# A change to a kernel

A Trainium2 kernel in Tile. Each change is traced through the code before it is run; then its result is given, and at the end why.

## The inputs

From the reference program:

~~~python
D_MODEL = 1024
BATCH = 1
SEQ = 512
DEPTH = 2
HEAD_DIM = 64
A_GROUPS = 4
A_WIDTH = A_GROUPS * HEAD_DIM
A_CHUNK = 128
B_HEADS = 4
B_WIDTH = B_HEADS * HEAD_DIM
RET_CHUNK = 128
ROPE_BASE = 10000.0
C_HEADS = 8
C_KV_HEADS = 2
C_WIDTH = C_HEADS * HEAD_DIM
C_KV_WIDTH = C_KV_HEADS * HEAD_DIM
CMP_BLOCK = 32
CMP_STRIDE = 16
SEL_BLOCK = 64
N_SEL = 8
WINDOW = 512
Q_BLOCK = 128
D_MIX = A_WIDTH + B_WIDTH + C_WIDTH
IN_COLS = 2 * A_WIDTH + 4 * B_WIDTH + C_WIDTH + 6 * C_KV_WIDTH + 3 * C_HEADS
D_FF = 2816
CONV_WIDTH = 3
DN_ALPHA = (2 * DEPTH) ** 0.25
DN_BETA = (8 * DEPTH) ** -0.25
LN_EPS = 1e-5
NEG = -1e30
BIG = 1e30
kernel_name = 'hymba_style_gmlp_retnet_nsa_deepnorm_block'
_first_inputs = setup_inputs
_narrow_inputs = setup_inputs
~~~

The reference program's inputs, by name, type and shape:

~~~text
x: float32 [1, 512, 1024]
c: float32 [1, 1024]
w_ada: float32 [2, 1024, 6144]
b_ada: float32 [2, 6144]
w_in: float32 [2, 1024, 2840]
a_ln_g: float32 [2, 4, 64]
a_ln_b: float32 [2, 4, 64]
a_ws: float32 [2, 4, 128, 128]
a_bs: float32 [2, 4, 128]
b_gn_g: float32 [2, 4, 64]
b_gn_b: float32 [2, 4, 64]
c_pos_k: float32 [2, 32, 64]
c_w1_k: float32 [2, 2048, 64]
c_w2_k: float32 [2, 64, 64]
c_pos_v: float32 [2, 32, 64]
c_w1_v: float32 [2, 2048, 64]
c_w2_v: float32 [2, 64, 64]
w_out: float32 [2, 1024, 1024]
ln1_g: float32 [2, 1024]
ln1_b: float32 [2, 1024]
w_up: float32 [2, 1024, 5632]
conv_w: float32 [2, 3, 5632]
conv_b: float32 [2, 5632]
w_down: float32 [2, 2816, 1024]
ln2_g: float32 [2, 1024]
ln2_b: float32 [2, 1024]
~~~

## The kernel

This version passes the check below. Parts that the changes do not touch are left out, as marked.

~~~python
import math
from contextlib import ExitStack
import numpy as np
import concourse.bass as bass
import concourse.tile as tile
from concourse import mybir
from concourse._compat import with_exitstack
F32 = mybir.dt.float32
F32R = mybir.dt.float32r
BF16 = mybir.dt.bfloat16
AF = mybir.ActivationFunctionType
OP = mybir.AluOpType
AX = mybir.AxisListType
P = 128
S = 512
D = 1024
NT = S // P
KD = D // P
L = 2
HD = 64
IN_COLS = 2840
DFF = 2816
NFF = DFF // P
EPS = 1e-5
ALPHA = (2 * L) ** 0.25
NEG = -1e30
NCMP = 31
PB = 6
C_ZA, C_QB, C_KB, C_VB, C_GB = 0, 512, 768, 1024, 1280
C_QC, C_KCM, C_VCM, C_KSL, C_VSL, C_KWN, C_VWN = 1536, 2048, 2176, 2304, 2432, 2560, 2688
_TABS = [("ident", P), ("cs", NT * 64), ("zx", 8), ("cdec", 2),
         ("m01", 32), ("gmask", P), ("vm", 2), ("cmask", P), ("mcmp", S)]
TAB = {}
# ... lines 34 to 37 left out
NTAB = _o
UNDO = [float(np.exp(-P * np.log1p(-np.exp2(-5.0 - h)))) for h in range(4)]
KTAB = TAB["cmask"][0]
def _tables():
    t = np.zeros((P, NTAB), np.float32)
    def put(name, a):
        a0, a1 = TAB[name]
        t[:, a0:a1] = np.asarray(a, np.float32).reshape(P, a1 - a0)
# ... lines 46 to 70 left out
class Weights:
    AHEAD = 2
    def __init__(self, nc, pool, jobs):
        self.nc, self.pool, self.jobs = nc, pool, jobs
        self.i = 0
        self.raw = {}
        self.parts = {}
        self.slots = {}
    def load(self, i):
        if i >= len(self.jobs) or i in self.raw or i in self.parts:
            return
        t = self.pool.tile([P, 1024], F32, tag="wraw", name="wraw", bufs=3)
        for view, src in self.jobs[i][2]:
            self.nc.sync.dma_start(view(t), src)
        self.raw[i] = t
    def split(self, i):
        if i >= len(self.jobs) or i in self.parts:
            return
        key, n, srcs = self.jobs[i]
# ... lines 90 to 94 left out
        if key in self.slots:
            hi, lo = self.slots[key]()
        else:
            hi = self.pool.tile([P, 1024], F32R, tag="whi", name="whi", bufs=3)
            lo = self.pool.tile([P, 1024], F32R, tag="wlo", name="wlo", bufs=3)
# ... lines 100 to 106 left out
        self.parts[i] = (hi, lo)
    def next(self, key, ahead=AHEAD, loads=3):
        i = self.i
        assert self.jobs[i][0] == key, (self.jobs[i][0], key)
        self.i += 1
        self.split(i)
        r = self.parts.pop(i)
        self.parts[i] = None
        raw = r.__class__ is not tuple
        for j in range(i + 1, i + 1 + ahead):
            if j < len(self.jobs) and self.jobs[j][1] != "raw":
                for j2 in range(i + 1, j):
                    self.load(j2)
                self.split(j)
        for j in range(i + 1, i + 1 + loads - raw):
            self.load(j)
        return r
@with_exitstack
def tile_trunk(ctx, tc, I, tab, out, dbg=None, layers=L):
    nc = tc.nc
    V, A, G, T = nc.vector, nc.scalar, nc.gpsimd, nc.tensor
    const = ctx.enter_context(tc.tile_pool(name="const", bufs=1))
    wpool = ctx.enter_context(tc.tile_pool(name="w", bufs=2))
    pool = ctx.enter_context(tc.tile_pool(name="sb", bufs=1))
    psum = ctx.enter_context(tc.tile_pool(name="ps", bufs=8, space=bass.MemoryType.PSUM))
    def ps():
        return psum.tile([P, 512], F32, tag="ps", name="ps")
    def t2(dt=F32):
        return pool.tile([P, 512], dt, tag="t2", name="t2", bufs=4)
    def m4(name):
        return pool.tile([P, 1024], F32, tag="m4", name=name, bufs=5)
    def big(name, dt=F32):
        return pool.tile([P, 13 * P], dt, tag="big", name=name, bufs=4)
    def pt(dt=F32):
        return pool.tile([P, 512], dt, tag="p", name="pt", bufs=PB)
    def hA(name, dt=F32R):
        return pool.tile([P, 4, 512], dt, tag="hA", name=name, bufs=4)
    def hB(name, dt=F32R):
        return pool.tile([P, 4, 512], dt, tag="hB", name=name, bufs=3)
    def h4(name, dt=F32R):
        return pool.tile([P, 2, 512], dt, tag="h4", name=name, bufs=2)
    def show(name, ap):
        if dbg is not None and name in dbg:
            nc.sync.dma_start(dbg[name], ap)
    def mark(name):
        if dbg is not None and "_mark" in dbg:
            dbg["_mark"](nc, name)
    def sub(o, a, hi):
        V.tensor_tensor(o, a, hi.bitcast(F32), op=OP.subtract)
    jobs = []
    def in_src(l, c0, w):
        return I["w_in"][l].rearrange("(k p) n -> p k n", p=P)[:, :, c0:c0 + w]
    def job_cols(key, l, parts, k0=0, k1=KD):
        tot = sum(w for _, w in parts)
        kk = k1 - k0
        srcs = []
        off = 0
        for c0, w in parts:
            srcs.append((lambda t, off=off, w=w, tot=tot, kk=kk:
                         t[:, :kk * tot].rearrange("p (k n) -> p k n", k=kk)[:, :, off:off + w],
                         in_src(l, c0, w)[:, k0:k1, :]))
            off += w
        jobs.append((key, kk * tot, srcs))
    ADA_RUNS = {0: (0, D), 1: (3 * D, 4 * D), 2: (2 * D, 5 * D)}
    ADA_AT = [n for n in range(4, 60) if n % 8 != 7]
    def ada_jobs(l, bank):
        wa = I["w_ada"][l].rearrange("(p k) n -> p k n", k=KD)
        return [(("ada", l, bank, k, h), "raw", [(lambda t: t[:, :D], wa[:, k, c0:c0 + D])])
                for k in range(KD) for h, c0 in enumerate(ADA_RUNS[bank])] + [None, None]
    def job_tm(key, l, parts):
        for h in range(2):
            job_cols(key + (h,), l, parts, 4 * h, 4 * h + 4)
    def job_rows(key, ap, r0, ncol, c0, nr):
        srcs = [(lambda t: t[:, :nr * ncol].rearrange("p (k n) -> p k n", k=nr),
                 ap[r0:r0 + nr * P, c0:c0 + ncol].rearrange("(k p) n -> p k n", p=P))]
        jobs.append((key, nr * ncol, srcs))
    VGK = ((0, 3), (3, 6), (6, 8))
    for l in range(layers):
# ... lines 185 to 200 left out
        for n in range(32):
            if n % 8 in (0, 2):
                nm, c0 = (("rq", C_QB), ("rk", C_KB), ("rv", C_VB), ("rg", C_GB))[n // 8]
                h = n % 8 // 2
                job_cols((nm, l, h), l, [(c0, 256)], 4 * h, 4 * h + 4)
            if n in ADA_AT and aj:
                j = aj.pop(0)
                if j:
                    jobs.append(j)
        jobs.extend(j for j in aj if j)
        for cc in range(4):
            for h in range(2):
                job_rows(("wo", l, cc, h), I["w_out"][l], 512 * h, 256, cc * 256, 4)
        wu = I["w_up"][l]
        for ct in range(NFF):
            for b in range(2):
                job_rows(("up", l, ct, b), wu, 0, P, b * DFF + ct * P, KD)
        for kk in range(NFF):
            job_rows(("dn", l, kk), I["w_down"][l], kk * P, D, 0, 1)
    ws = Weights(nc, wpool, jobs)
    tb = const.tile([P, KTAB], F32, name="tb")
    nc.sync.dma_start(tb, tab[:, :KTAB])
# ... lines 223 to 225 left out
    def tabv(name):
        a, b = TAB[name]
        return tb[:, a:b]
    ident = tabv("ident")
    cs = tabv("cs").rearrange("p (c s f) -> p c s f", c=NT, s=2)
    identb = const.tile([P, P], BF16, name="identb")
    V.tensor_copy(identb, ident)
    cmaskb = const.tile([P, P], BF16, name="cmaskb")
    V.tensor_copy(cmaskb, tm_)
    mcmpb = const.tile([P, S], BF16, name="mcmpb")
    V.tensor_copy(mcmpb, tm2)
    mhalf = const.tile([P, 16], F32, name="mhalf")
    V.memset(mhalf, -0.5)
    cin = const.tile([P, KD], F32, name="cin")
    nc.sync.dma_start(cin, I["c"].rearrange("b (p k) -> p (b k)", k=KD))
    ce = const.tile([P, KD], F32, name="ce")
    A.activation(ce, cin, AF.Exp, scale=-1.0)
# ... lines 243 to 245 left out
    ones = const.tile([P, 32], F32, name="ones")
    V.memset(ones, 1.0)
    XA = const.tile([P, NT, D], F32, name="xa")
    X = [XA[:, t, :] for t in range(NT)]
    def bcast_row(dst, src):
        nc.sync.dma_start(dst, src[None, :].to_broadcast([P, src.shape[0]]))
    def ada_bank(l, bank):
        pm = ps()
        bt = ada_bias(l, bank)
        for k in range(KD):
            for h in range(2):
                raw = ws.next(("ada", l, bank, k, h))
                for a2 in range(2):
                    a = 2 * h + a2
                    T.matmul(pm[32 * a:32 * a + 32, :], ce[:, k:k + 1].to_broadcast([P, 32]), raw[:, a2 * 512:(a2 + 1) * 512],
                             start=(k == 0), stop=(k == KD - 1), tile_position=(0, 32 * a))
                yield
        yield from ada_finish(l, bank, pm, bt)
    def ada_dve(l, bank):
        accs = []
        bt = ada_bias(l, bank)
        for c0 in ADA_RUNS[bank]:
            acc = m4("acc")
            accs.append(acc)
            for k in range(KD):
                raw = big("araw")[:, :D]
                nc.gpsimd.dma_start(raw, I["w_ada"][l].rearrange("(p k) n -> p k n", k=KD)[:, k, c0:c0 + D])
                if k == 0:
                    V.tensor_scalar(acc, raw, ce[:, 0:1], None, op0=OP.mult)
                else:
                    V.scalar_tensor_tensor(acc, raw, ce[:, k:k + 1], acc, op0=OP.mult, op1=OP.add)
                yield
# ... lines 278 to 283 left out
    def ada_bias(l, bank):
        bt = pool.tile([P, 512], F32, tag="adab", name="adab", bufs=1)
        for a in range(4):
            c0 = ADA_RUNS[bank][a // 2] + 512 * (a % 2)
            nc.gpsimd.dma_start(bt[32 * a:32 * a + 32, :], I["b_ada"][l][None, c0:c0 + 512].to_broadcast([32, 512]))
        return bt
    def ada_finish(l, bank, pm, bt):
        ms = pool.tile([P, 512], F32, tag="modg", name="modg", bufs=1) if bank == 2 else bt
# ... lines 292 to 294 left out
        if bank != 2:
            pc = ps()
            for j in range(4):
                T.transpose(pc[:, j * P:(j + 1) * P], ms[:, j * P:(j + 1) * P], ident)
            res = pool.tile([P, 2, KD], F32, tag="modc", name="modc", bufs=3)
            V.tensor_copy(res.rearrange("p s (a j) -> p (s a) j", j=4),
                          pc.rearrange("p (j s x) -> p s j x", j=4, s=4)[:, :, :, 0])
            V.tensor_scalar(res[:, 1, :], res[:, 1, :], 1.0, None, op0=OP.add)
        ada_out[l, bank] = res
        yield
    ada_out = {}
    UP_HALVES = 1
    IN_HALVES = 2
    LAST = 4
    def ada_ahead(l):
        for bank in range(3):
            yield from ada_dve(l, bank)
    def run(g):
        for _ in g:
            pass
    def params(l):
        rows = t2()[:68, :P]
        for j, nm in enumerate(("ln1_g", "ln1_b", "ln2_g", "ln2_b")):
            nc.sync.dma_start(rows[8 * j:8 * j + 8, :], I[nm][l].rearrange("(k p) -> k p", p=P))
        for j, nm in enumerate(("c_pos_k", "c_pos_v")):
            nc.sync.dma_start(rows[32 + 16 * j:48 + 16 * j, :],
                              I[nm][l].rearrange("(m a) d -> m (a d)", a=2))
        nc.sync.dma_start(rows[64:68, :], I["a_bs"][l])
        cw = t2()[:44, :].rearrange("k (w p) -> k w p", w=4)
        nc.sync.dma_start(cw[:, 0:3, :], I["conv_w"][l].rearrange("w (k p) -> k w p", p=P))
        nc.sync.dma_start(cw[:, 3, :], I["conv_b"][l].rearrange("(k p) -> k p", p=P))
        pp = ps()
        T.transpose(pp[:, 0:68], rows, ident[:68, :68])
        for j in range(4):
            T.transpose(pp[:, 68 + 44 * j:112 + 44 * j], cw[:, j, :], ident[:44, :44])
        cols = pool.tile([P, 244], F32, tag="pcol", name="pcol", bufs=2)
        V.tensor_copy(cols, pp[:, :244])
        return dict(ln1g=cols[:, 0:8], ln1b=cols[:, 8:16], ln2g=cols[:, 16:24], ln2b=cols[:, 24:32],
                    pos=[cols[:, 32:48], cols[:, 48:64]], bs=cols[:, 64:68],
                    cw=cols[:, 68:244].rearrange("p (w k) -> p w k", w=4))
    def affine(mc, g=None, b=None):
        ab = pool.tile([P, 2, KD], F32, tag="ab", name="ab", bufs=1)
        if g is None:
            V.tensor_copy(ab[:, 0, :], mc[:, 1, :])
            V.tensor_copy(ab[:, 1, :], mc[:, 0, :])
        else:
            V.tensor_tensor(ab[:, 0, :], mc[:, 1, :], g, op=OP.mult)
            V.tensor_tensor(ab[:, 1, :], mc[:, 1, :], b, op=OP.mult)
            V.tensor_tensor(ab[:, 1, :], ab[:, 1, :], mc[:, 0, :], op=OP.add)
        return ab
    def to_h(t, src, ab, hh, hl):
        for q in range(2):
            pb = ps()
            for j in range(4):
                c = 4 * q + j
                T.transpose(pb[:, j * P:(j + 1) * P], src[:, c * P:(c + 1) * P], ident)
            h32 = t2()
            for j in range(4):
                c = 4 * q + j
                o, i = h32[:, j * P:(j + 1) * P], pb[:, j * P:(j + 1) * P]
                if j % 2:
                    A.activation(o, i, AF.Identity, bias=ab[:, 1, c:c + 1], scale=ab[:, 0, c:c + 1])
                else:
                    V.tensor_scalar(o, i, ab[:, 0, c:c + 1], ab[:, 1, c:c + 1], op0=OP.mult, op1=OP.add)
            A.copy(hh[q][:, :, t * P:(t + 1) * P], h32.rearrange("p (j n) -> p j n", j=4))
            parts = hl[q] if isinstance(hl[q], tuple) else (hl[q],)
            w = 4 // len(parts)
            for j, part in enumerate(parts):
                sub(part[:, :, t * P:(t + 1) * P],
                    h32.rearrange("p (j n) -> p j n", j=4)[:, w * j:w * j + w],
                    hh[q][:, w * j:w * j + w, t * P:(t + 1) * P])
    def mm3(o, lh, ll, rh, rl, first, last):
        T.matmul(o, lh, rh, start=first, stop=False)
        T.matmul(o, lh, rl, start=False, stop=False)
        T.matmul(o, ll, rh, start=False, stop=last)
    def hpart(h, k):
        t = h[k // 4]
        if isinstance(t, tuple):
            return t[k % 4 // 2][:, k % 2, :]
        return t[:, k % 4, :]
    def norm64(x, gt, bt_):
        xg = x.rearrange("p (n d) -> p n d", d=HD)
        ng = 8
        st = pool.tile([P, 4, ng], F32, tag="nst", name="nst", bufs=2)
        V.reduce_sum(st[:, 0, :], xg, axis=AX.X)
        V.tensor_scalar(st[:, 1, :], st[:, 0, :], -1.0 / HD, None, op0=OP.mult)
        V.tensor_tensor(xg, xg, st[:, 1, :, None].to_broadcast([P, ng, HD]), op=OP.add)
        sq = t2()
        A.activation(sq, x, AF.Square)
        V.reduce_sum(st[:, 2, :], sq.rearrange("p (n d) -> p n d", d=HD), axis=AX.X)
        V.tensor_scalar(st[:, 2, :], st[:, 2, :], 1.0 / HD, EPS, op0=OP.mult, op1=OP.add)
        G.tensor_tensor(st[:, 3, :], st[:, 2, :], mhalf[:, :ng], op=OP.pow)
        V.tensor_tensor(xg, xg, st[:, 3, :, None].to_broadcast([P, ng, HD]), op=OP.mult)
        xn = x.rearrange("p (n f) -> p n f", f=256)
        V.tensor_tensor(xn, xn, gt[:, None, :].to_broadcast([P, 2, 256]), op=OP.mult)
        V.tensor_tensor(xn, xn, bt_[:, None, :].to_broadcast([P, 2, 256]), op=OP.add)
    def compress_load(l):
        w1 = []
        for nm in ("c_w1_k", "c_w1_v"):
            w = big("w1")[:, :1024].rearrange("p (m e) -> p m e", m=16)
            nc.sync.dma_start(w, I[nm][l].rearrange("(m p) e -> p m e", p=P))
            w1.append(w)
        w2 = pool.tile([64, 2, P], F32, tag="cw2", name="cw2", bufs=1)
        nc.sync.dma_start(w2[:, 0, 0:64], I["c_w2_k"][l])
        nc.sync.dma_start(w2[:, 0, 64:128], I["c_w2_k"][l])
        nc.sync.dma_start(w2[:, 1, 0:64], I["c_w2_v"][l])
        return w1, w2
    def compress_in(pk, pos):
        F = big("F")[:, :1024].rearrange("p (h g n m) -> p h g n m", h=2, g=2, n=32)
        for h in range(2):
            for g in range(2):
                for a in range(2):
                    src = pk[64 * g:64 * g + 64, :].rearrange("p (n m a) -> p a n m", n=32, a=2)[:, a]
                    V.tensor_tensor(F[64 * a:64 * a + 64, h, g], src,
                                    pos[64 * a:64 * a + 64, None, 8 * h:8 * h + 8].to_broadcast([64, 32, 8]),
                                    op=OP.add)
        return F
    def compress_mm(F, w1):
        pc = ps()
        for m in range(16):
            h = m // 8
            T.matmul(pc[:64, :62], w1[:, m, :], F[:, h, :, h:h + 31, m % 8], start=(m == 0), stop=(m == 15))
        return pc
    for l in range(layers):
        mark(f"{l}ada")
        if l == 0:
            hh = [hA("hh0"), hA("hh1")]
            hl = [hA("hl0"), hA("hl1")]
        else:
            hh, hl = nxt_h
        def fm(key, o, halves=False):
            wh, wl = ws.next(key)
            for n0, n1 in (((0, 256), (256, 512)) if halves else ((0, 512),)):
                for k in range(KD):
                    c = slice(k * P, (k + 1) * P)
                    mm3(o[:, n0:n1], wh[:, c], wl[:, c], hpart(hh, k)[:, n0:n1], hpart(hl, k)[:, n0:n1],
                        k == 0 and n0 == 0, k == KD - 1 and n1 == 512)
        def tm(wt, o, t, n, k0, k1, first, last):
            wh, wl = [w[:, :(k1 - k0) * n].rearrange("p (k n) -> p k n", n=n) for w in wt]
            for k in range(k0, k1):
                sl = slice(t * P, (t + 1) * P)
                a, b = hpart(hh, k)[:, sl], hpart(hl, k)[:, sl]
                T.matmul(o, a, wh[:, k - k0, :], start=(first and k == 0), stop=False)
                T.matmul(o, a, wl[:, k - k0, :], start=False, stop=False)
                T.matmul(o, b, wh[:, k - k0, :], start=False, stop=(last and k == KD - 1))
        def tm_all(key, done):
            wts = []
            for tp in range(2):
                bank = ps()
                for h in range(2):
                    if not tp:
                        wts.append(ws.next(key + (h,)))
                    for s_ in range(2):
                        tm(wts[h], bank[:, s_ * 256:(s_ + 1) * 256], 2 * tp + s_, 256, 4 * h, 4 * h + 4,
                           s_ == 0, s_ == 1)
                        if h and s_:
                            done(tp, bank)
                        yield
        mark(f"{l}in")
        Q = [hB("q0"), hB("q1")] if l else None
        def put_q(r, pq):
            qa, qb = Q[0][:, r, :], Q[1][:, r, :]
            A.activation(qa[0:64], pq[0:64], AF.Copy, scale=HD ** -0.5)
            A.activation(qb[64:128], pq[64:128], AF.Copy, scale=HD ** -0.5)
            V.scalar_tensor_tensor(qa[64:128], pq[0:64], HD ** -0.5, qa[0:64].bitcast(F32),
                                   op0=OP.mult, op1=OP.subtract)
            V.scalar_tensor_tensor(qb[0:64], pq[64:128], HD ** -0.5, qb[64:128].bitcast(F32),
                                   op0=OP.mult, op1=OP.subtract)
        cmp_ps = []
        if l:
            par = params(l)
            w1, w2 = compress_load(l)
            for j, nm in enumerate(("kc", "vc")):
                pk = ps()
                fm((nm, l), pk, j < IN_HALVES)
                cmp_ps.append(compress_in(pk, par["pos"][j]))
            for r in range(4):
                pq = ps()
                fm(("q", l, r), pq)
                put_q(r, pq)
        else:
            ab = pool.tile([P, 2, KD], F32, tag="ab", name="ab", bufs=1)
            wa = I["w_ada"][0].rearrange("(p k) n -> p k n", k=KD)
            xv = I["x"][0].rearrange("(t p) d -> p t d", p=P)
            banks = [ps() for _ in range(6)]
            raws = {}
            def start_load(k):
                if k >= KD:
                    return
                c = slice(k * P, (k + 1) * P)
                nc.sync.dma_start(XA[:, :, c], xv[:, :, c])
                r = hB("a0", F32).rearrange("p a n -> p (a n)").rearrange("p (k s n) -> p k s n", k=KD, s=2)
                for s_ in range(2):
                    nc.sync.dma_start(r[:, :, s_, :], wa[:, :, s_ * D + k * P:s_ * D + (k + 1) * P])
                raws[k] = r
                ws.load(k)
            start_load(0)
            rows16 = t2()[:16, :P]
# ... lines 493 to 495 left out
            bcol = pool.tile([P, 16], F32, tag="bcol", name="bcol", bufs=1)
            V.tensor_copy(bcol, pb[:, 0:16])
            start_load(1)
            def start_h(k):
                r = raws.pop(k)
                acc = pt()[:, :256].rearrange("p (s n) -> p s n", s=2)
                for k2 in range(KD):
                    if k2 == 0:
                        V.tensor_scalar(acc, r[:, 0], ce[:, 0:1], None, op0=OP.mult)
                    else:
                        V.scalar_tensor_tensor(acc, r[:, k2], ce[:, k2:k2 + 1], acc, op0=OP.mult, op1=OP.add)
                pc = ps()
                for s_ in range(2):
                    T.matmul(pc[:, s_:s_ + 1], acc[:, s_, :], ones[:, 0:1], start=True, stop=True)
                V.tensor_scalar(ab[:, 1, k:k + 1], pc[:, 0:1], bcol[:, k:k + 1], None, op0=OP.add)
                V.tensor_scalar(ab[:, 0, k:k + 1], pc[:, 1:2], bcol[:, 8 + k:9 + k], 1.0, op0=OP.add, op1=OP.add)
                pb = ps()
                for t in range(NT):
                    T.transpose(pb[:, t * P:(t + 1) * P], XA[:, t, k * P:(k + 1) * P], ident)
                h32 = t2()
                A.activation(h32, pb, AF.Identity, bias=ab[:, 1, k:k + 1], scale=ab[:, 0, k:k + 1])
                A.copy(hpart(hh, k), h32)
                sub(hpart(hl, k), h32, hpart(hh, k))
            start_h(0)
            for k in range(KD):
                start_load(k + 2)
                if k + 1 < KD:
                    start_h(k + 1)
                wh, wl = ws.next(("s", k), 0, 0)
                for j in range(6):
                    c = slice(j * P, (j + 1) * P)
                    mm3(banks[j], wh[:, c], wl[:, c], hpart(hh, k), hpart(hl, k), k == 0, k == KD - 1)
            for t in range(NT):
                G.tensor_scalar(X[t], X[t], ALPHA, None, op0=OP.mult)
            par = params(l)
            w1, w2 = compress_load(l)
            for j in range(2):
                cmp_ps.append(compress_in(banks[4 + j], par["pos"][j]))
            Q = [hB("q0"), hB("q1")]
            for r in range(4):
                put_q(r, banks[r])
        PC, CS = [], []
        def cmp_scores(kc):
            for g in range(2):
                pc = ps()
                for r in range(4):
                    T.matmul(pc[32 * r:32 * r + 32, :], kc[:, g * 32:(g + 1) * 32], Q[g][:, r, :].bitcast(F32),
                             start=True, stop=True, tile_position=(0, 32 * r))
                CS.append(pool.tile([P, 512], F32, tag="yc", name="cs", bufs=2))
                V.tensor_tensor(CS[g], pc, mcmpb, op=OP.add)
        def cmp_softmax(tp):
# ... lines 547 to 554 left out
            sm = pool.tile([P, 3, 16], F32, tag="csm", name="csm", bufs=2)
# ... lines 556 to 568 left out
        def cmp_transpose(tp, p):
            if not PC:
                PC.extend(pool.tile([P, 512], F32, tag="pcT", name="pcT", bufs=2) for _ in range(2))
            pT = ps()
            for ii in range(2):
                for g in range(2):
                    T.transpose(pT[:, (2 * g + ii) * P:(2 * g + ii + 1) * P],
                                p[:, (2 * ii + g) * P:(2 * ii + g + 1) * P], ident)
            for g in range(2):
                A.copy(PC[g][:, tp * 256:(tp + 1) * 256], pT[:, g * 256:(g + 1) * 256])
        U, Vv = m4("U"), m4("Vv")
        for j, (nm, dst) in enumerate((("za0", U), ("za1", Vv))):
            run(tm_all((nm, l), lambda tp, pz, dst=dst: A.activation(
                dst[:, tp * 512:(tp + 1) * 512], pz, AF.Gelu_apprx_tanh)))
            if j == 0:
                hid = t2()[:64, :256].rearrange("p (g r n) -> p g r n", g=2, r=4)
                hk = pool.tile([64, 2, 32], F32, tag="hk", name="hk", bufs=1)
# ... lines 586 to 598 left out
                kc = pool.tile([P, 64], F32, tag="kc", name="kc", bufs=1)
                A.copy(kc, pc[:, 0:64])
                vcs = pool.tile([P, 2, 2, HD], F32, tag="vcs", name="vcs", bufs=1)
# ... lines 602 to 607 left out
        VS = h4("vs", F32).rearrange("p b (t n) -> p b t n", t=NT)
        gates = pool.tile([P, NT, 24], F32, tag="gates", name="gates", bufs=1)
# ... lines 610 to 620 left out
        def gmlp():
            al = pool.tile([P, 2, 256], F32, tag="al", name="al", bufs=1)
# ... lines 623 to 645 left out
        KH = hB("kh")
        KL = h4("kl")
# ... lines 648 to 664 left out
        RB = {}
        def retention():
            bl = pool.tile([P, 2, 256], F32, tag="al", name="bl", bufs=1)
            bcast_row(bl[:, 0, :], I["b_gn_g"][l].rearrange("g d -> (g d)"))
            bcast_row(bl[:, 1, :], I["b_gn_b"][l].rearrange("g d -> (g d)"))
            R = [m4("rot").rearrange("p (c n) -> p c n", c=NT) for _ in range(2)]
# ... lines 671 to 688 left out
                def put(tp, pz, j=j):
                    for s in range(2):
                        rotate(pz[:, s * 256:(s + 1) * 256], R[j][:, 2 * tp + s, :], 2 * tp + s,
                               zx[:, 4 * j:4 * j + 4])
# ... lines 693 to 695 left out
            def put_g(tp, pz):
                d = gb[:, tp * 512:(tp + 1) * 512]
                A.activation(d, pz, AF.Exp, scale=-1.0)
                V.tensor_scalar(d, d, 1.0, None, op0=OP.add)
                V.reciprocal(d, d)
                V.tensor_tensor(d, d, pz, op=OP.mult)
# ... lines 702 to 704 left out
            st = pool.tile([P, 4, HD], F32, tag="state", name="state", bufs=1)
# ... lines 706 to 761 left out
        YC = {}
        def scores(hp, b, i):
# ... lines 764 to 776 left out
            sm = pool.tile([P, 3, 2], F32, tag="sm", name="sm", bufs=4)
# ... lines 778 to 791 left out
        def transposes(i, pp, PT):
            for e in range(2):
                pb = ps()
                for j in range(i + 1):
                    T.transpose(pb[:, j * P:(j + 1) * P], pp[e][:, j * P:(j + 1) * P], ident)
                A.copy(PT[e][:, i:i + 3 * i + 1:3, :], pb[:, :(i + 1) * P].rearrange("p (j q) -> p j q", q=P))
        def pv_mm(hp, b, PT, po):
# ... lines 799 to 810 left out
            YC[hp] = pool.tile([P, 512], F32, tag="yc", name="yc", bufs=2)
            A.copy(YC[hp], po)
        def attention():
            units = [(hp, b, i) for hp in range(4) for b in range(2) for i in range(NT)]
            LOOK = 2
            pend = {}
            PT = po = None
            for u, (hp, b, i) in enumerate(units):
# ... lines 819 to 821 left out
                if i == 0:
                    PT = [big("pT").rearrange("p (a q) -> p a q", q=P) for _ in range(2)]
# ... lines 824 to 833 left out
        def filler():
            ada = (x for bank in (1, 2) for x in ada_bank(l, bank)) if l == 0 else iter(())
            for n, ev in enumerate(retention()):
                yield ev
                if n in ADA_AT:
                    next(ada, None)
            yield from ada
        yh = yl = None
        def put_y(c, src):
            q, j = divmod(c, 4)
            A.copy(yh[q][:, j, :], src)
            sub(yl[q][:, j, :], src, yh[q][:, j, :])
        fg = filler()
        mark(f"{l}att")
        ypend = []
        for ev in attention():
            if ev is not None:
                ypend.append(ev[1])
            mark(f"{l}fill")
            ev2 = next(fg, None)
            mark(f"{l}att")
            if ev2 == "projected":
                yh = [hA("yh0"), hA("yh1")]
                yl = [hA("yl0"), hA("yl1")]
            if yh is not None:
                for m in ypend:
                    put_y(4 + m, YC[m])
# ... lines 861 to 864 left out
        for m in ypend:
            put_y(4 + m, YC[m])
        for j, src in enumerate((U, RB["yb"])):
            s3 = src.rearrange("p (c f) -> p c f", c=NT)
            for f in range(2):
# ... lines 870 to 872 left out
                put_y(2 * j + f, pb)
        show(f"ya{l}", U)
        show(f"yb{l}", RB["yb"])
        show(f"yc{l}", yh[1].bitcast(F32))
        def rows(l, goff, gname, bname, scale):
            gr = m4("grow")
            for a in range(2):
                G.partition_broadcast(gr[:, a * 512:(a + 1) * 512],
                                      ada_out[l, 2][32 * (goff + a):32 * (goff + a) + 1, :], channels=P)
            lg_, lb_ = m4("lg"), m4("lb")
            bcast_row(lg_, I[gname][l])
            bcast_row(lb_, I[bname][l])
            if scale != 1.0:
                for r in (lg_, lb_):
                    tc.keep_in_program_order(G.tensor_scalar(r, r, scale, None, op0=OP.mult))
            return gr, lg_, lb_
        def gains(t, lgr, lbr):
            tc.keep_in_program_order(G.tensor_tensor(X[t], X[t], lgr, op=OP.mult))
            G.tensor_tensor(X[t], X[t], lbr, op=OP.add)
        def resid(t, c0, n, o, gr, eng):
            tmp = t2()[:, :n]
            V.tensor_tensor(tmp, o, gr[:, c0:c0 + n], op=OP.mult)
            eng.tensor_tensor(X[t][:, c0:c0 + n], X[t][:, c0:c0 + n], tmp, op=OP.add)
        def stats(t, st, nst):
            mv = pool.tile([P, 4], F32, tag="mv", name="mv", bufs=4)
            V.bn_aggr(mv[:, 0:2], st[:, :nst, :])
            G.tensor_scalar(mv[:, 2:3], mv[:, 1:2], EPS, None, op0=OP.add)
            G.tensor_tensor(mv[:, 3:4], mv[:, 2:3], mhalf[:, 0:1], op=OP.pow)
            return mv
        def normalize(t, mv):
            V.tensor_scalar(X[t], X[t], mv[:, 0:1], mv[:, 3:4], op0=OP.subtract, op1=OP.mult)
        mark(f"{l}wout")
        gr, lgr, lbr = rows(l, 0, "ln1_g", "ln1_b", ALPHA)
        ab = affine(ada_out[l, 1], par["ln1g"], par["ln1b"])
        h2h = [hB("h2h0"), hB("h2h1")]
        h2l = [hB("h2l0"), (h4("h2l1"), h4("h2l2"))]
        bst = [pool.tile([P, 4, 6], F32, tag="bst", name="bst", bufs=4) for _ in range(NT)]
        def pair_slots(*tags):
            tg = iter(tags)
            shape = {"big": ([P, 13 * P], 4), "m4": ([P, 1024], 5)}
            def one():
                t = next(tg)
                return pool.tile(shape[t][0], F32R, tag=t, name="wx", bufs=shape[t][1])[:, :1024]
            return lambda: (one(), one())
        ws.slots[("wo", l, 2, 1)] = pair_slots("big", "big")
        ws.slots[("wo", l, 3, 0)] = pair_slots("big", "big")
        ws.slots[("wo", l, 3, 1)] = pair_slots("m4", "m4")
        wo = {}
        def wo_mm(cc, t, po):
            sl = slice(t * P, (t + 1) * P)
            for k in range(8):
                wh, wl = wo[cc, k // 4]
                mm3(po, hpart(yh, k)[:, sl], hpart(yl, k)[:, sl], wh[:, k % 4, :], wl[:, k % 4, :], k == 0, k == 7)
        def wo_get(cc, hf, ahead=Weights.AHEAD):
            wo[cc, hf] = [w.rearrange("p (k n) -> p k n", k=4) for w in ws.next(("wo", l, cc, hf), ahead)]
        for cc in range(2):
            for hf in range(2):
                wo_get(cc, hf)
            for t in range(NT):
                po = ps()[:, :256]
                wo_mm(cc, t, po)
                resid(t, cc * 256, 256, po, gr, V if t == NT - 1 else G)
                V.bn_stats(bst[t][:, cc, :], X[t][:, cc * 256:(cc + 1) * 256])
        for cc in range(2, 4):
            for hf in range(2):
                wo_get(cc, hf, 0 if cc == 3 and hf else Weights.AHEAD)
        for t in range(NT):
            for cc in range(2, 4):
                po = ps()[:, :256]
                wo_mm(cc, t, po)
                resid(t, cc * 256, 256, po, gr, V if t == NT - 1 else G)
                V.bn_stats(bst[t][:, cc, :], X[t][:, cc * 256:(cc + 1) * 256])
            normalize(t, stats(t, bst[t], 4))
            if t:
                to_h(t - 1, X[t - 1], ab, h2h, h2l)
        to_h(NT - 1, X[NT - 1], ab, h2h, h2l)
        for t in range(NT):
            gains(t, lgr, lbr)
            show(f"x1_{l}_{t}", X[t])
        mark(f"{l}up")
        gr, lgr, lbr = rows(l, 2, "ln2_g", "ln2_b", ALPHA if l + 1 < layers else 1.0)
        GT = [hA(f"g{q}", F32) for q in range(4)]
        def gsl(ct):
            if ct < 16:
                return GT[ct // 4][:, ct % 4, :]
            return GX[(ct - 16) // 3][:, (ct - 16) % 3, :]
        GX = []
        cwc = par["cw"]
        ahead = ada_ahead(l + 1) if l + 1 < layers else iter(())
        for ct in range(NFF):
            if ct == 16:
                GX.extend([big("gx")[:, :1536].rearrange("p (a n) -> p a n", a=3) for _ in range(2)])
            ts_ = []
            wts, pas = [], []
            for b in range(2):
                wts.append(ws.next(("up", l, ct, b)))
                pas.append(ps())
            for n0, n1 in (((0, 256), (256, 512)) if ct < UP_HALVES else ((0, 512),)):
                for b in range(2):
                    for k in range(KD):
                        c = slice(k * P, (k + 1) * P)
                        wh, wl = wts[b][0][:, c], wts[b][1][:, c]
                        mm3(pas[b][:, n0:n1], wh, wl, hpart(h2h, k)[:, n0:n1], hpart(h2l, k)[:, n0:n1],
                            k == 0 and n0 == 0, k == KD - 1 and n1 == 512)
            for b in range(2):
                pa = pas[b]
                a = t2()
                cx = b * NFF + ct
                A.activation(a, pa, AF.Identity, bias=cwc[:, 3, cx:cx + 1], scale=cwc[:, 2, cx:cx + 1])
                V.scalar_tensor_tensor(a[:, 1:], pa[:, :-1], cwc[:, 1, cx:cx + 1], a[:, 1:], op0=OP.mult, op1=OP.add)
                V.scalar_tensor_tensor(a[:, 2:], pa[:, :-2], cwc[:, 0, cx:cx + 1], a[:, 2:], op0=OP.mult, op1=OP.add)
                ts_.append(a)
            A.activation(ts_[0], ts_[0], AF.Silu)
            V.tensor_tensor(gsl(ct), ts_[0], ts_[1], op=OP.mult)
            for _ in range(3):
                next(ahead, None)
        run(ahead)
        mark(f"{l}down")
        pd = [[ps() for _ in range(2)] for _ in range(NT)]
        if l + 1 < layers:
            ab = affine(ada_out[l + 1, 0], par["ln2g"], par["ln2b"])
            nxt_h = ([hA("hh0"), hA("hh1")], [hA("hl0"), hA("hl1")])
        bst = [pool.tile([P, 4, 6], F32, tag="bst", name="bst", bufs=4) for _ in range(NT)]
        for ct in range(NFF - LAST, NFF):
            def slot(last=ct == NFF - 1):
                if last:
                    return [h4("wx").rearrange("p a n -> p (a n)") for _ in range(2)]
                t = hB("wx").rearrange("p (h a) n -> p h (a n)", h=2)
                return t[:, 0, :], t[:, 1, :]
            ws.slots["dn", l, ct] = slot
        gtail = []
        def gsplit(ct):
            if ct <= NFF - LAST:
                gh, gl = pt(F32R), pt(F32R)
            else:
                if not gtail:
                    gtail.extend(big("gt", F32R)[:, :1536].rearrange("p (a n) -> p a n", a=3) for _ in range(2))
                gh, gl = [g[:, ct - (NFF - LAST) - 1, :] for g in gtail]
            A.copy(gh, gsl(ct))
            sub(gl, gsl(ct), gh)
            return gh, gl
        gs = {0: gsplit(0)}
        def down(t, half, ct, gp, wt):
            sl = slice(t * P, (t + 1) * P)
            wh, wl = [w[:, half * 512:(half + 1) * 512] for w in wt]
            mm3(pd[t][half], gp[0][:, sl], gp[1][:, sl], wh, wl, ct == 0, ct == NFF - 1)
        for ct in range(NFF - LAST):
            wt = ws.next(("dn", l, ct))
            gs[ct + 1] = gsplit(ct + 1)
            gp = gs.pop(ct)
            for t in range(NT):
                for half in range(2):
                    down(t, half, ct, gp, wt)
        mark(f"{l}dlast")
        wts = {}
        for ct in range(NFF - LAST, NFF):
            wts[ct] = ws.next(("dn", l, ct))
            if ct + 1 < NFF:
                gs[ct + 1] = gsplit(ct + 1)
        def finish(t, mv):
            if l + 1 < layers:
                to_h(t, X[t], ab, *nxt_h)
        for t in range(NT):
            for half in range(2):
                for ct in range(NFF - LAST, NFF):
                    down(t, half, ct, gs[ct], wts[ct])
            for half in range(2):
                resid(t, half * 512, 512, pd[t][half], gr, V if t == NT - 1 else G)
                V.bn_stats(bst[t][:, half, :], X[t][:, half * 512:(half + 1) * 512])
            mv = stats(t, bst[t], 2)
            if l + 1 < layers:
                normalize(t, mv)
                if t:
                    finish(t - 1, None)
            else:
                V.scalar_tensor_tensor(X[t], X[t], mv[:, 0:1], lgr, op0=OP.subtract, op1=OP.mult)
                V.scalar_tensor_tensor(X[t], X[t], mv[:, 3:4], lbr, op0=OP.mult, op1=OP.add)
                nc.sync.dma_start(out[0, t * P:(t + 1) * P, :], X[t])
        if l + 1 < layers:
            finish(NT - 1, None)
            for t in range(NT):
                gains(t, lgr, lbr)
_INS = ['x', 'c', 'w_ada', 'b_ada', 'w_in', 'a_ln_g', 'a_ln_b', 'a_ws', 'a_bs', 'b_gn_g', 'b_gn_b',
        'c_pos_k', 'c_w1_k', 'c_w2_k', 'c_pos_v', 'c_w1_v', 'c_w2_v', 'w_out', 'ln1_g', 'ln1_b',
        'w_up', 'conv_w', 'conv_b', 'w_down', 'ln2_g', 'ln2_b']
_OUTS = [((1, S, D), 'float32')]
def kernel(**inputs):
    import concourse.bacc as _bacc
    from concourse.bass_utils import run_bass_kernel_spmd as _run
    nc = _bacc.Bacc("TRN2", target_bir_lowering=False, num_devices=1)
    arrays, ins = {}, {}
    for name in _INS:
        a = np.ascontiguousarray(inputs[name])
        arrays[f"in_{name}_dram"] = a
        ins[name] = nc.dram_tensor(f"in_{name}_dram", a.shape, mybir.dt.from_np(a.dtype), kind="ExternalInput").ap()
    tabs = _tables()
    arrays["in_tables_dram"] = tabs
    tab = nc.dram_tensor("in_tables_dram", tabs.shape, F32, kind="ExternalInput").ap()
    shape, dtype = _OUTS[0]
    out = nc.dram_tensor("out_0_dram", shape, mybir.dt.from_np(np.dtype(dtype)), kind="ExternalOutput").ap()
# ... lines 1073 to 1077 left out
~~~

## The check

Each version is built for the chip and then run in the instruction-level simulator with its race detector on. The run must end, and the outputs must be finite and agree with the reference within bounds. A version can fail by a data race, a semaphore race, a deadlock, NaN or inf, wrong values, a read of memory that it has not written, or a refusal by the build. The simulator fills memory that was never written with NaN and refuses most reads of bytes that still belong to an earlier tile. Tile gives a tile its slot at its first write; tiles of one tag take their slots in the order in which the code first writes them, while other ready work may be reordered; a deadlock over slots is found when the kernel is built.

## Change 1, to the kernel above

~~~diff
--- before.py
+++ after.py
@@ -303,8 +303,7 @@
         ada_out[l, bank] = res
         yield
     ada_out = {}
-    UP_HALVES = 1
-    IN_HALVES = 2
+    IN_HALVES = 4
     LAST = 4
     def ada_ahead(l):
         for bank in range(3):
@@ -356,13 +355,13 @@
                     A.activation(o, i, AF.Identity, bias=ab[:, 1, c:c + 1], scale=ab[:, 0, c:c + 1])
                 else:
                     V.tensor_scalar(o, i, ab[:, 0, c:c + 1], ab[:, 1, c:c + 1], op0=OP.mult, op1=OP.add)
-            A.copy(hh[q][:, :, t * P:(t + 1) * P], h32.rearrange("p (j n) -> p j n", j=4))
+            hi = hh[q].rearrange("p j n -> p (j n)")[:, t * 512:(t + 1) * 512]
+            A.copy(hi, h32)
             parts = hl[q] if isinstance(hl[q], tuple) else (hl[q],)
-            w = 4 // len(parts)
+            w = 512 // len(parts)
             for j, part in enumerate(parts):
-                sub(part[:, :, t * P:(t + 1) * P],
-                    h32.rearrange("p (j n) -> p j n", j=4)[:, w * j:w * j + w],
-                    hh[q][:, w * j:w * j + w, t * P:(t + 1) * P])
+                sub(part.rearrange("p j n -> p (j n)")[:, t * w:(t + 1) * w], h32[:, w * j:w * (j + 1)],
+                    hi[:, w * j:w * (j + 1)])
     def mm3(o, lh, ll, rh, rl, first, last):
         T.matmul(o, lh, rh, start=first, stop=False)
         T.matmul(o, lh, rl, start=False, stop=False)
@@ -372,6 +371,12 @@
         if isinstance(t, tuple):
             return t[k % 4 // 2][:, k % 2, :]
         return t[:, k % 4, :]
+    def htok(h, k, t0, t1):
+        t, j = h[k // 4], k % 4
+        if isinstance(t, tuple):
+            t, j = t[j // 2], j % 2
+        v = t.rearrange("p j n -> p (j n)").rearrange("p (t j n) -> p t j n", t=NT, n=P)
+        return v[:, t0, j, :] if t1 == t0 + 1 else v[:, t0:t1, j, :]
     def norm64(x, gt, bt_):
         xg = x.rearrange("p (n d) -> p n d", d=HD)
         ng = 8
@@ -422,18 +427,21 @@
             hl = [hA("hl0"), hA("hl1")]
         else:
             hh, hl = nxt_h
-        def fm(key, o, halves=False):
-            wh, wl = ws.next(key)
-            for n0, n1 in (((0, 256), (256, 512)) if halves else ((0, 512),)):
-                for k in range(KD):
-                    c = slice(k * P, (k + 1) * P)
-                    mm3(o[:, n0:n1], wh[:, c], wl[:, c], hpart(hh, k)[:, n0:n1], hpart(hl, k)[:, n0:n1],
-                        k == 0 and n0 == 0, k == KD - 1 and n1 == 512)
+        def hx(h, k, t0, t1):
+            return htok(h, k, t0, t1) if l else hpart(h, k)[:, t0 * P:t1 * P]
+        def fm(key, o, part=None, wt=None):
+            wt = wt or ws.next(key)
+            n0, n1 = (0, 512) if part is None else (256 * part, 256 * part + 256)
+            for k in range(KD):
+                c = slice(k * P, (k + 1) * P)
+                oo = o[:, n0:n1].rearrange("p (t n) -> p t n", n=P) if l else o[:, n0:n1]
+                mm3(oo, wt[0][:, c], wt[1][:, c], hx(hh, k, n0 // P, n1 // P), hx(hl, k, n0 // P, n1 // P),
+                    k == 0 and n0 == 0, k == KD - 1 and n1 == 512)
+            return wt
         def tm(wt, o, t, n, k0, k1, first, last):
             wh, wl = [w[:, :(k1 - k0) * n].rearrange("p (k n) -> p k n", n=n) for w in wt]
             for k in range(k0, k1):
-                sl = slice(t * P, (t + 1) * P)
-                a, b = hpart(hh, k)[:, sl], hpart(hl, k)[:, sl]
+                a, b = hx(hh, k, t, t + 1), hx(hl, k, t, t + 1)
                 T.matmul(o, a, wh[:, k - k0, :], start=(first and k == 0), stop=False)
                 T.matmul(o, a, wl[:, k - k0, :], start=False, stop=False)
                 T.matmul(o, b, wh[:, k - k0, :], start=False, stop=(last and k == KD - 1))
@@ -462,16 +470,27 @@
                                    op0=OP.mult, op1=OP.subtract)
         cmp_ps = []
         if l:
-            par = params(l)
+            par = next_par
+            keys = [("kc", l), ("vc", l)] + [("q", l, r) for r in range(4)]
+            banks, wts = [], []
+            for j in range(IN_HALVES):
+                if j == 2:
+                    last_h()
+                banks.append(ps())
+                wts.append(fm(keys[j], banks[j], 0))
+            if IN_HALVES <= 2:
+                last_h()
             w1, w2 = compress_load(l)
-            for j, nm in enumerate(("kc", "vc")):
-                pk = ps()
-                fm((nm, l), pk, j < IN_HALVES)
-                cmp_ps.append(compress_in(pk, par["pos"][j]))
-            for r in range(4):
-                pq = ps()
-                fm(("q", l, r), pq)
-                put_q(r, pq)
+            for j in range(6):
+                if j < IN_HALVES:
+                    fm(keys[j], banks[j], 1, wts[j])
+                else:
+                    banks.append(ps())
+                    fm(keys[j], banks[j])
+                if j < 2:
+                    cmp_ps.append(compress_in(banks[j], par["pos"][j]))
+                else:
+                    put_q(j - 2, banks[j])
         else:
             ab = pool.tile([P, 2, KD], F32, tag="ab", name="ab", bufs=1)
             wa = I["w_ada"][0].rearrange("(p k) n -> p k n", k=KD)
@@ -935,7 +954,7 @@
                 V.bn_stats(bst[t][:, cc, :], X[t][:, cc * 256:(cc + 1) * 256])
         for cc in range(2, 4):
             for hf in range(2):
-                wo_get(cc, hf, 0 if cc == 3 and hf else Weights.AHEAD)
+                wo_get(cc, hf)
         for t in range(NT):
             for cc in range(2, 4):
                 po = ps()[:, :256]
@@ -945,12 +964,9 @@
             normalize(t, stats(t, bst[t], 4))
             if t:
                 to_h(t - 1, X[t - 1], ab, h2h, h2l)
-        to_h(NT - 1, X[NT - 1], ab, h2h, h2l)
-        for t in range(NT):
-            gains(t, lgr, lbr)
-            show(f"x1_{l}_{t}", X[t])
+        ws.slots["up", l, 1, 1] = pair_slots("m4", "m4")
+        n_up = (lgr, lbr)
         mark(f"{l}up")
-        gr, lgr, lbr = rows(l, 2, "ln2_g", "ln2_b", ALPHA if l + 1 < layers else 1.0)
         GT = [hA(f"g{q}", F32) for q in range(4)]
         def gsl(ct):
             if ct < 16:
@@ -959,21 +975,32 @@
         GX = []
         cwc = par["cw"]
         ahead = ada_ahead(l + 1) if l + 1 < layers else iter(())
+        def up_mm(ct, part=None, got=None):
+            wts, pas = got or ([], [])
+            n0, n1 = (0, 512) if part is None else (256 * part, 256 * part + 256)
+            for b in range(2):
+                if not got:
+                    wts.append(ws.next(("up", l, ct, b)))
+                    pas.append(ps())
+                for k in range(KD):
+                    c = slice(k * P, (k + 1) * P)
+                    mm3(pas[b][:, n0:n1].rearrange("p (t n) -> p t n", n=P), wts[b][0][:, c], wts[b][1][:, c],
+                        htok(h2h, k, n0 // P, n1 // P), htok(h2l, k, n0 // P, n1 // P),
+                        k == 0 and n0 == 0, k == KD - 1 and n1 == 512)
+            return pas if part is None else (wts, pas)
+        first = [up_mm(0, 0)]
+        to_h(NT - 1, X[NT - 1], ab, h2h, h2l)
+        first.append(up_mm(1, 0))
+        up_ps = {ct: up_mm(ct, 1, first[ct])[1] for ct in range(2)}
+        for t in range(NT):
+            gains(t, *n_up)
+            show(f"x1_{l}_{t}", X[t])
+        gr, lgr, lbr = rows(l, 2, "ln2_g", "ln2_b", ALPHA if l + 1 < layers else 1.0)
         for ct in range(NFF):
             if ct == 16:
                 GX.extend([big("gx")[:, :1536].rearrange("p (a n) -> p a n", a=3) for _ in range(2)])
             ts_ = []
-            wts, pas = [], []
-            for b in range(2):
-                wts.append(ws.next(("up", l, ct, b)))
-                pas.append(ps())
-            for n0, n1 in (((0, 256), (256, 512)) if ct < UP_HALVES else ((0, 512),)):
-                for b in range(2):
-                    for k in range(KD):
-                        c = slice(k * P, (k + 1) * P)
-                        wh, wl = wts[b][0][:, c], wts[b][1][:, c]
-                        mm3(pas[b][:, n0:n1], wh, wl, hpart(h2h, k)[:, n0:n1], hpart(h2l, k)[:, n0:n1],
-                            k == 0 and n0 == 0, k == KD - 1 and n1 == 512)
+            pas = up_ps.pop(ct) if ct in up_ps else up_mm(ct)
             for b in range(2):
                 pa = pas[b]
                 a = t2()
@@ -987,6 +1014,8 @@
             for _ in range(3):
                 next(ahead, None)
         run(ahead)
+        if l + 1 < layers:
+            next_par = params(l + 1)
         mark(f"{l}down")
         pd = [[ps() for _ in range(2)] for _ in range(NT)]
         if l + 1 < layers:
@@ -1030,8 +1059,7 @@
             if ct + 1 < NFF:
                 gs[ct + 1] = gsplit(ct + 1)
         def finish(t, mv):
-            if l + 1 < layers:
-                to_h(t, X[t], ab, *nxt_h)
+            to_h(t, X[t], ab, *nxt_h)
         for t in range(NT):
             for half in range(2):
                 for ct in range(NFF - LAST, NFF):
@@ -1049,9 +1077,10 @@
                 V.scalar_tensor_tensor(X[t], X[t], mv[:, 3:4], lbr, op0=OP.mult, op1=OP.add)
                 nc.sync.dma_start(out[0, t * P:(t + 1) * P, :], X[t])
         if l + 1 < layers:
-            finish(NT - 1, None)
-            for t in range(NT):
-                gains(t, lgr, lbr)
+            def last_h(done=finish, gains=gains, lgr=lgr, lbr=lbr):
+                done(NT - 1, None)
+                for t in range(NT):
+                    gains(t, lgr, lbr)
 _INS = ['x', 'c', 'w_ada', 'b_ada', 'w_in', 'a_ln_g', 'a_ln_b', 'a_ws', 'a_bs', 'b_gn_g', 'b_gn_b',
         'c_pos_k', 'c_w1_k', 'c_w2_k', 'c_pos_v', 'c_w1_v', 'c_w2_v', 'w_out', 'ln1_g', 'ln1_b',
         'w_up', 'conv_w', 'conv_b', 'w_down', 'ln2_g', 'ln2_b']
~~~

### Trace

1. Hunks in order.
 - `UP_HALVES` goes and `IN_HALVES` becomes 4.
 - `to_h` writes token-major, contiguous per token tile.
 - `htok` reads that layout.
 - `hx`, `fm` and `tm` choose the layout by `l`.
 - Layer 1 input: `next_par`, two first halves, `last_h`, two more first halves, then second halves (tags ps, whi, wlo, big, hB).
 - `wo_get` always splits ahead.
 - `to_h(NT-1)` and `gains` move behind `up_mm(0, 0)`; job `("up", l, 1, 1)` gets two m4 slots.
 - `up_mm` replaces the inline up loop, and `rows` moves later.
 - `params(l + 1)` runs before down.
 - `finish` loses its `if`; `last_h` defers layer 0's tail.

2. Does the layout round-trip? `hi` is flat [512t, 512t+512), with feature j at 512t+128j+n. `htok` views 2048 as (t=4, j=4, n=128), so `v[:, t, j, :]` starts at 512t+128j. For t=3, j=3 that is 1920, ending at 2048. For the tuple, w = 256, tile h4 has 1024 elements, and the view is t=4, j=2. The write at 256t+128j' is read as `t[j // 2]`, j % 2. For j=3, t=2 the part is 1 at 512+128=640, and the write is `h32[:, 256:512]` to [512,768), second half at 640. Both agree.

3. Who still reads the old layout? `yh` and `yl` are written by `put_y` and read by `hpart(...)[:, sl]`, both feature-major. Layer 0 `hh` is written through `hpart`, and `hx` gives `hpart` when `l` is 0. Outside `to_h`, `h2h` is read only in `up_mm`, through `htok`. Layer 1 `hh` comes from `nxt_h` and goes through `hx`. Left-out projection lines may call `fm(key, o)` or `tm`; those signatures still work, and nothing is guessed beyond that.

4. Are the operands legal? The moving operand is [128, 2 or 4, 128] with a step of 512 elements inside a partition, at most 512 columns. The output is a same-shaped view within one bank. In `tm` the stationary operand is one contiguous 128 by 128. Dim 0 alone gives the partitions, as the Trainium skill's SBUF page requires.

5. Accumulation bits. Part 0 has `start` at k=0 on columns 0..255. Part 1 passes `k == 0 and n0 == 0`, which is False. By the Trainium skill's PSUM page, the first matmul clears the bits of the whole 2 KiB bank, so columns 256..511 are overwritten at k=0 of part 1 and then accumulated. No other `start` hits those banks, since each `ps()` is its own bank. Stop comes at k=7 with n1=512. Values are right.

6. Up-phase weight slots. whi has 3. The wo jobs (2,1), (3,0) and (3,1) sit in big, big and m4. That leaves wo(2,0), up(0,0) and up(0,1) in whi. up(1,0) takes the slot of wo(2,0), whose last matmul precedes in the code. up(1,1) goes to m4, and its slot entry is set before `next(("up", l, 0, 1))` first splits it; `wo_get(3, 1)` splits only as far as up(0,1). up(2,0) waits for up(0,0), released by `up_mm(0, 1, ...)`, whose operands are already provided for. This chain ends.

7. m4 has 5: gr, lg, lb and the wo(3,1) pair. The up(1,1) pair takes what wo(3,1) frees. The next gr, lg, lb follow gr's last `resid`, the `gains`, and the up(1,1) matmuls. None of these waits for the new rows. The accumulators of `ada_dve` come after; three rows plus two accumulators make 5.

8. Layer 1 weight slots. kc, vc and q0 fill whi and wlo. `next(("vc", l))` emits the split of q1, needing a fourth slot, while kc is held until `fm(keys[0], banks[0], 1, wts[0])`. In code order, q1's part 0 stands before that release. Is this a cycle? The kc second half reads kc's own weights, bank 0 (already written) and tokens 256..511 written by the down tail and `last_h`. It reads nothing of q1, and its accumulation chain is only in bank 0.

9. Does tag order add an edge there? The ps order is kc, vc, two transpose banks, q0, q1. All ps tiles that kc part 1 or `last_h` need come before q1's. The t2 tiles of `last_h` likewise depend on nothing later. `last_h` is ready work that may pass the waiting split, and kc part 1 may pass q1's matmuls. Then kc is released, q1 is split, and its part 0 runs. The edges go down tail, `last_h`, kc part 1, q1 split, q1 matmul: acyclic under the stated scheduling rule. An in-order reading would deadlock, so this is the tightest spot.

10. wraw, 3 slots: q1's raw tile is held while its split waits, and once q2 and q3 are loaded the following loads wait behind it. Nothing in the kc path is still raw, because kc's split is complete. The chain drains once kc is released.

11. PSUM count: kc, vc, q0 and q1 plus two transpose banks are 6 of 8. q2 and q3 follow, while `compress_in` and `put_q` free the early banks. `pd` is freed by `resid` before. In up, two banks, two transposes and two banks give 6. Both fit.

12. Late binding. `finish` reads `ab` and `nxt_h` when called. In layer 1, `ab` is next assigned at `affine(ada_out[l, 1], ...)`, after `last_h`. `gains`, `lgr` and `lbr` are bound as defaults. `par` remains layer 0's for `affine(..., par["ln2g"], ...)`, since the new dictionary is `next_par`. pcol has 2 buffers, so both live together.

13. Order on X. `to_h(NT - 1)` reads the normalized X[3], and `gains` is emitted after it in both places, so the tracked write-after-read holds. The next `resid` comes later in either case. First halves read token tiles 0 and 1, written by `to_h(0)` and `to_h(1)`; tiles 2 and 3 are read only after `last_h` in the code.

14. Other tags. big: two w1 plus two F make 4, and the gx and gt tiles end with down. hB q0 and q1 are first written in `put_q`, after the dn slots' matmuls. `hA` keeps its previous order. `up_mm(ct, 1, first[ct])[1]` yields `pas`, and `up_mm(ct)` with part None also returns `pas`.

15. Forecast: no fault is met in the printed lines. The riskiest new access is the fourth whi/wlo tile for q1 while kc is held. It is closed by `fm(keys[j], banks[j], 1, wts[j])`, which depends on nothing of q1 and can be scheduled first. The remaining risk is a slot deadlock found at build. A pass is expected.

Verdict before the run: it passes the check (chance of passing: 73 in 100).

### Result

The version passed the check.

## Why change 1 passed

A near version read memory that it had not written, or went out of bounds:

~~~text
RuntimeError: Attempt to read data for sbuf tensor hh0_5602 (id: 661) accessed memory that's potentially conflicting with
  - g0_3643 (line 143, id: 410)
~~~

From that version to this one:

~~~diff
--- before.py
+++ after.py
@@ -1060,6 +1060,5 @@
                 gs[ct + 1] = gsplit(ct + 1)
         def finish(t, mv):
-            if l + 1 < layers:
-                to_h(t, X[t], ab, *nxt_h)
+            to_h(t, X[t], ab, *nxt_h)
         for t in range(NT):
             for half in range(2):
~~~

The easiest place to break is `finish`, now called late. Layer 0 only defines `last_h`, and the input phase of layer 1 calls it. Python reads a closure's free variables at the call, so inside `done(NT - 1, None)` the name `l` is 1. With two layers, `if l + 1 < layers` would then be false.

The near version keeps that `if`. Its calls `finish(t - 1, None)` run while `l` is 0 and fill token tiles 0 to 2. The deferred call skips `to_h`, so tile 3 of the next layer's h is missing: flat elements 1536 to 2047 of each hA tile.

`hh0` and `g0` share tag `hA` with 4 buffers. The message fits: a read of `hh0` meets bytes that still belong to `g0`. It names no reading instruction; likely it is a second-half matmul, whose `hx(hh, k, 2, 4)` covers tile 3.

This version calls `to_h(t, X[t], ab, *nxt_h)` without the test. Both callers already stand under a layer check, so nothing is lost. `ab` and `nxt_h` still hold the values made for layer 1, and `gains`, `lgr` and `lbr` are bound as defaults. The deciding rule comes from the code and Python's closures; the memory rule comes from the check and the message.

On a chip. No chip run of this version is shown, and a pass in the simulator leaves that open.

The trace in hindsight. Step 12 is the decisive place: it tests late binding for `ab`, `nxt_h`, `gains`, `lgr` and `lbr`, but never for `l`, the one name that broke the near version. Step 1 saw that "`finish` loses its `if`" and no later step asked why.

One false step. Step 4: "with a step of 512 elements" does not hold for the tuple parts of `h2l`; a [P, 2, 512] tile viewed with 4 token tiles steps 256. Legality is unaffected.

Steps 8 to 10 leaned on the scheduler passing a waiting split, and on job and split lines partly left out. The pass settles that no slot deadlock arises from the fourth weight tile while kc is held.

To carry over. When a call to a nested function is deferred into the next trip of a loop, list every free variable it reads, the loop index in its conditions included, and evaluate each at the moment of the call.
